# Rework of the tail of the last token product: order of the final sums, root, row scaling and output stores for the two token halves

A Trainium2 kernel in Tile, reviewed for correctness before it was run.

## The reference

~~~python
import jax, jax.numpy as jnp
from jax import lax
import numpy as np
D_MODEL = 2048
BATCH = 1
SEQ = 256
DEPTH = 2
N_MIXERS = 4
EPS = 1e-6
CHUNK = 64
RET_HEADS = 8
RET_DK = D_MODEL // RET_HEADS
RET_DV = 2 * RET_DK
RET_IN = 2 * RET_HEADS * RET_DK + 2 * RET_HEADS * RET_DV
ROPE_BASE = 10000.0
CONV_WIDTH = 3
GLA_HEADS = 4
GLA_DK = D_MODEL // 2 // GLA_HEADS
GLA_DV = D_MODEL // GLA_HEADS
GLA_GATE_RANK = 16
GLA_GATE_TAU = 16.0
GLA_IN = 2 * GLA_HEADS * GLA_DK + 2 * GLA_HEADS * GLA_DV + GLA_GATE_RANK
POOL_WINDOWS = (2, 4, 8, 16)
POOL_GROUPS = len(POOL_WINDOWS)
POOL_GROUP = D_MODEL // POOL_GROUPS
D_FF = -(-8 * D_MODEL // (3 * 256)) * 256
N_RET = (DEPTH + 3) // N_MIXERS
N_CONV = (DEPTH + 2) // N_MIXERS
N_GLA = (DEPTH + 1) // N_MIXERS
N_POOL = DEPTH // N_MIXERS
kernel_name = "interleaved_hybrid_ret_conv_gla_pool_adaln"
def rms_norm(x, gain=None):
    xf = x.astype(jnp.float32)
    y = xf * lax.rsqrt(jnp.mean(xf * xf, axis=-1, keepdims=True) + EPS)
    if gain is not None:
        y = y * gain.astype(jnp.float32)
    return y
def rope(t, cos, sin):
    t = t.astype(jnp.float32)
    half = t.shape[-1] // 2
    t1, t2 = t[..., :half], t[..., half:]
    return jnp.concatenate([t1 * cos - t2 * sin, t2 * cos + t1 * sin], axis=-1)
def chunked_gated_linear_attention(q, k, v, log_a):
    B, H, S, dk = q.shape
    dv = v.shape[-1]
    n = S // CHUNK
    def to_chunks(t):
        t = t.astype(jnp.float32)
        return t.reshape(t.shape[0], t.shape[1], n, CHUNK, t.shape[-1]).transpose(2, 0, 1, 3, 4)
    qc, kc, vc, gc = to_chunks(q), to_chunks(k), to_chunks(v), to_chunks(log_a)
    causal = jnp.tril(jnp.ones((CHUNK, CHUNK), dtype=bool))
    def step(state, inp):
        qi, ki, vi, gi = inp
        b = jnp.cumsum(gi, axis=-2)
        b_last = b[..., -1:, :]
        q_dec = qi * jnp.exp(b)
        k_dec = ki * jnp.exp(-b)
        scores = jnp.where(causal, jnp.einsum('bhid,bhjd->bhij', q_dec, k_dec), 0.0)
        o = jnp.einsum('bhij,bhjv->bhiv', scores, vi) + jnp.einsum('bhid,bhdv->bhiv', q_dec, state)
        k_carry = ki * jnp.exp(b_last - b)
        state = jnp.exp(b_last)[..., 0, :, None] * state + jnp.einsum('bhjd,bhjv->bhdv', k_carry, vi)
        return state, o
    state0 = jnp.zeros((B, H, dk, dv), jnp.float32)
    _, o = lax.scan(step, state0, (qc, kc, vc, gc))
    return o.transpose(1, 2, 0, 3, 4).reshape(B, H, S, dv)
def split_heads(t, n_heads):
    B, S, W = t.shape
    return t.reshape(B, S, n_heads, W // n_heads).transpose(0, 2, 1, 3)
def merge_heads(t):
    B, H, S, d = t.shape
    return t.transpose(0, 2, 1, 3).reshape(B, S, H * d)
def retention_mixer(h, cos, sin, w_in, w_out):
    B, S, _ = h.shape
    qk_w, v_w = RET_HEADS * RET_DK, RET_HEADS * RET_DV
    q, k, v, g = jnp.split(h @ w_in, [qk_w, 2 * qk_w, 2 * qk_w + v_w], axis=-1)
    q = rope(split_heads(q, RET_HEADS), cos, sin)
    k = rope(split_heads(k, RET_HEADS), cos, sin) * (RET_DK ** -0.5)
    v = split_heads(v, RET_HEADS)
    log_gamma = jnp.log1p(-jnp.exp2(-5.0 - jnp.arange(RET_HEADS, dtype=jnp.float32)))
    log_a = jnp.broadcast_to(log_gamma[None, :, None, None], (1, RET_HEADS, S, 1))
    o = rms_norm(chunked_gated_linear_attention(q, k, v, log_a))
    o = merge_heads(o).astype(h.dtype)
    return ((jax.nn.silu(g) * o) @ w_out).astype(h.dtype)
def short_conv_mixer(h, w_in, conv_w, w_out):
    S = h.shape[1]
    b_gate, c_gate, u = jnp.split(h @ w_in, 3, axis=-1)
    u = c_gate * u
    up = jnp.pad(u, ((0, 0), (CONV_WIDTH - 1, 0), (0, 0)))
    y = sum(conv_w[j] * up[:, j:j + S] for j in range(CONV_WIDTH))
    return ((b_gate * y) @ w_out).astype(h.dtype)
def gla_mixer(h, w_in, w_gate_up, b_gate, w_out):
    qk_w, v_w = GLA_HEADS * GLA_DK, GLA_HEADS * GLA_DV
    q, k, v, g, z = jnp.split(h @ w_in, [qk_w, 2 * qk_w, 2 * qk_w + v_w, 2 * qk_w + 2 * v_w], axis=-1)
    log_a = jax.nn.log_sigmoid((z @ w_gate_up + b_gate).astype(jnp.float32)) / GLA_GATE_TAU
    q = split_heads(q, GLA_HEADS).astype(jnp.float32) * (GLA_DK ** -0.5)
    o = chunked_gated_linear_attention(q, split_heads(k, GLA_HEADS), split_heads(v, GLA_HEADS),
                                       split_heads(log_a, GLA_HEADS))
    o = merge_heads(rms_norm(o)).astype(h.dtype)
    return ((jax.nn.silu(g) * o) @ w_out).astype(h.dtype)
def pool_mixer(h, w_group, scale):
    B, S, D = h.shape
    hf = h.astype(jnp.float32).reshape(B, S, POOL_GROUPS, POOL_GROUP)
    cs = jnp.concatenate([jnp.zeros((B, 1, POOL_GROUPS, POOL_GROUP), jnp.float32),
                          jnp.cumsum(hf, axis=1)], axis=1)
    t = jnp.arange(S)
    pooled = []
    for gi, win in enumerate(POOL_WINDOWS):
        start = jnp.maximum(t + 1 - win, 0)
        total = cs[:, 1:, gi] - cs[:, start, gi]
        count = (t + 1 - start).astype(jnp.float32)
        pooled.append(total / count[None, :, None])
    mixed = jnp.stack(pooled, axis=2) - hf
    y = jnp.einsum('bsgp,gpq->bsgq', mixed, w_group.astype(jnp.float32)).reshape(B, S, D)
    return (y * scale).astype(h.dtype)
def swiglu(h, w_in, w_out):
    a, b = jnp.split(h @ w_in, 2, axis=-1)
    return (jax.nn.silu(a) * b) @ w_out
def _normal(key, shape, scale):
    return jax.random.normal(key, shape, jnp.float32) * scale
def setup_inputs(seed: int = 0) -> dict:
    key = jax.random.key(seed)
    ks = jax.random.split(key, 20)
    D = D_MODEL
    return {
        "x": _normal(ks[0], (BATCH, SEQ, D), 1.0),
        "c": _normal(ks[1], (BATCH, D), 1.0),
        "positions": jnp.broadcast_to(jnp.arange(SEQ, dtype=jnp.int32), (BATCH, SEQ)),
        "w_mod": _normal(ks[2], (DEPTH, D, 6 * D), 0.5 * D ** -0.5),
        "b_mod": _normal(ks[3], (DEPTH, 6 * D), 0.02),
        "norm1_g": 1.0 + _normal(ks[4], (DEPTH, D), 0.02),
        "norm2_g": 1.0 + _normal(ks[5], (DEPTH, D), 0.02),
        "ret_w_in": _normal(ks[6], (N_RET, D, RET_IN), D ** -0.5),
        "ret_w_out": _normal(ks[7], (N_RET, RET_HEADS * RET_DV, D), (RET_HEADS * RET_DV) ** -0.5),
        "conv_w_in": _normal(ks[8], (N_CONV, D, 3 * D), D ** -0.5),
        "conv_w": _normal(ks[9], (N_CONV, CONV_WIDTH, D), CONV_WIDTH ** -0.5),
        "conv_w_out": _normal(ks[10], (N_CONV, D, D), D ** -0.5),
        "gla_w_in": _normal(ks[11], (N_GLA, D, GLA_IN), D ** -0.5),
        "gla_w_gate_up": _normal(ks[12], (N_GLA, GLA_GATE_RANK, GLA_HEADS * GLA_DK), GLA_GATE_RANK ** -0.5),
        "gla_b_gate": _normal(ks[13], (N_GLA, GLA_HEADS * GLA_DK), 0.02),
        "gla_w_out": _normal(ks[14], (N_GLA, GLA_HEADS * GLA_DV, D), (GLA_HEADS * GLA_DV) ** -0.5),
        "pool_w": _normal(ks[15], (N_POOL, POOL_GROUPS, POOL_GROUP, POOL_GROUP), POOL_GROUP ** -0.5),
        "pool_scale": 1.0 + _normal(ks[16], (N_POOL, D), 0.1),
        "ffn_w_in": _normal(ks[17], (DEPTH, D, 2 * D_FF), D ** -0.5),
        "ffn_w_out": _normal(ks[18], (DEPTH, D_FF, D), D_FF ** -0.5),
        "final_g": 1.0 + _normal(ks[19], (D,), 0.02),
    }
def reference(x, c, positions, w_mod, b_mod, norm1_g, norm2_g, ret_w_in, ret_w_out,
              conv_w_in, conv_w, conv_w_out, gla_w_in, gla_w_gate_up, gla_b_gate, gla_w_out,
              pool_w, pool_scale, ffn_w_in, ffn_w_out, final_g):
    half = RET_DK // 2
    inv_freq = jnp.power(ROPE_BASE, -jnp.linspace(0.0, 1.0, half, dtype=jnp.float32))
    ang = positions.astype(jnp.float32)[:, None, :, None] * inv_freq
    cos, sin = jnp.cos(ang), jnp.sin(ang)
    c_act = jax.nn.silu(c)
    for i in range(DEPTH):
        mod = (c_act @ w_mod[i] + b_mod[i])[:, None, :]
        sh1, sc1, g1, sh2, sc2, g2 = jnp.split(mod, 6, axis=-1)
        h = (rms_norm(x, norm1_g[i]) * (1.0 + sc1) + sh1).astype(x.dtype)
        m, j = i % N_MIXERS, i // N_MIXERS
        if m == 0:
            y = retention_mixer(h, cos, sin, ret_w_in[j], ret_w_out[j])
        elif m == 1:
            y = short_conv_mixer(h, conv_w_in[j], conv_w[j], conv_w_out[j])
        elif m == 2:
            y = gla_mixer(h, gla_w_in[j], gla_w_gate_up[j], gla_b_gate[j], gla_w_out[j])
        else:
            y = pool_mixer(h, pool_w[j], pool_scale[j])
        x = (x + g1 * y).astype(x.dtype)
        h = (rms_norm(x, norm2_g[i]) * (1.0 + sc2) + sh2).astype(x.dtype)
        x = (x + g2 * swiglu(h, ffn_w_in[i], ffn_w_out[i])).astype(x.dtype)
    return rms_norm(x, final_g).astype(x.dtype)
_drawn_inputs = setup_inputs
def setup_inputs(seed=0):
    import zlib
    import numpy as np
    out = dict(_drawn_inputs(seed))
    spreads = {}
    factors = {'norm1_g': 3.43, 'norm2_g': 6.381, 'final_g': 2.92}
    for name, (base, spread) in spreads.items():
        noise = np.random.default_rng([zlib.crc32(name.encode()), seed]).standard_normal(out[name].shape)
        drawn = base * np.exp(spread * noise) if base else spread * noise
        out[name] = __import__('jax').numpy.asarray(drawn.astype(out[name].dtype))
    for name, factor in factors.items():
        out[name] = (out[name] * factor).astype(out[name].dtype)
    return out
~~~

## The kernel before

This version passed the check below.

Parts that the change does not touch are left out, as marked.

~~~python
import math
from contextlib import ExitStack
import numpy as np
import concourse.bass as bass
import concourse.tile as tile
from concourse import mybir
from concourse._compat import with_exitstack
F32 = mybir.dt.float32
F32R = mybir.dt.float32r
I32 = mybir.dt.int32
AF = mybir.ActivationFunctionType
ALU = mybir.AluOpType
PSUM = bass.MemoryType.PSUM
P = 128
D = 2048
S = 256
KT = D // P
DEPTH = 2
EPS = 1e-6
HEADS = 8
DK = 256
DV = 512
DFF = 5632
FT = DFF // P
CONV_W = 3
ROPE_BASE = 10000.0
CHUNK = 2048
HALF = 1024
SPANS = (((0, 1), (0, 5)), ((2, 3), (0, 9)), ((0, 1), (5, 13)), ((4,), (0, 16)))
HEAD_ORDER = (4, 0, 2, 1, 5, 3, 6, 7)
ROW_STEPS = 2.0
START_RAWS = 4
LEAD = 6
ROOTS_AT, SPREAD_AT = 1, 3
LEAD_RET, LEAD_CONV, LEAD_FFN = 6, 4, 2
AHEAD = 2
MOD_LEAD = 64
MOST = 0.045
MOD_PRIO = -300
ADD_PRIO = -100
STEPS = (6, 26)
GAP_EVERY = 384
TOKEN_LAYERS = (1,)
PART_TILES = (20, 24)
IN_SEVENS = {0: (), 1: (2, 4, 6)}
OUT_SEVENS = {0: 3, 1: 4}
RAW_BUFS = 3
PART_BUFS = 4
ROW_AT = 64
HROWS = KT * 2 * (S + 2) + 2 * S
SCRATCH = 2048
Q0, K0, V0, G0 = 0, HEADS * DK, 2 * HEADS * DK, 2 * HEADS * DK + HEADS * DV
SH1, SC1, GT1, SH2, SC2, GT2 = range(6)
class Group:
# ... lines 55 to 64 left out
    def sevens(cols, ks):
        g = Group(cols, DV, ks)
        g.seven = True
        return g
    def blocks(self):
        if self.seven:
            (a, b), (c, d) = self.ks, self.cols
            return [(a, c, DV), (b, c, DV), (b, d, DV), (a, d, DV)]
        return [(k, c, w) for k in self.ks for c, w in self.items]
    def taken(self):
        return [(n, None, DV) for n in range(7)] if self.seven else self.blocks()
def ret_in_groups():
    qk, v = [], []
# ... lines 78 to 95 left out
def out_groups(parts, tail, lead):
# ... lines 97 to 102 left out
    return out
def halves(rows):
    n = rows // P // 2
    return [range(n), range(n, 2 * n)]
def head_rows():
# ... lines 108 to 118 left out
def ffn_token_groups(layer):
    n = KT // 2
    rows = [(2 * i, 2 * i + 1) for i in range(n)]
    tiles = DV // P
    ins, outs, at = [], [], 0
    for part, size in enumerate(PART_TILES):
        groups = []
        for j in range(at // tiles, (at + size) // tiles):
# ... lines 127 to 129 left out
            else:
                groups.append(token_group([j * DV, DFF + j * DV], rows, [rows[i] for i in IN_SEVENS[layer]]))
        ins.append(groups)
        pairs = [(at + 2 * i, at + 2 * i + 1) for i in range(size // 2)]
# ... lines 134 to 140 left out
        outs.append([])
        for half in range(2):
            c = half * 2 * DV
            outs[-1].append(token_group([c, c + DV], mixed, sevens))
        at += size
    return ins, outs
RET_SPANS, RET_HEADS = ret_in_groups()
FIRST_KS = SPANS[0][1][1]
RET_OUT = out_groups(head_rows(), DV // P, LEAD_RET)
CONV_IN = conv_in_groups()
CONV_OUT = out_groups([range(KT)], 1, LEAD_CONV)[0]
FFN_IN = ffn_in_groups()
FFN_OUT = out_groups(halves(DFF), 2, LEAD_FFN)
FFN_TOKENS = {layer: ffn_token_groups(layer) for layer in TOKEN_LAYERS}
# ... lines 155 to 181 left out
def laid_out(arrays):
    total = sum(w for _, _, g in in_use_order() for _, _, w in g.blocks())
    out = np.empty((total // CHUNK, P, CHUNK), np.float32)
    at = 0
    for key, i, g in in_use_order():
        assert not g.seven or at % CHUNK == 0
        for k, c, width in g.blocks():
            o = at % CHUNK
            out[at // CHUNK, :, o : o + width] = arrays[key][i, k * P : (k + 1) * P, c : c + width]
            at += width
    assert at == total and total % CHUNK == 0
    return out
def columns(v):
# ... lines 195 to 203 left out
def trunk(ctx: ExitStack, tc: tile.TileContext, x_in, c_in, pos_in, w_mod, cols_in, tab_in, row_in, w_all, out):
    nc = tc.nc
    const = ctx.enter_context(tc.tile_pool(name="const", bufs=1))
    work = ctx.enter_context(tc.tile_pool(name="work", bufs=2))
    wpool = ctx.enter_context(tc.tile_pool(name="wpool", bufs=PART_BUFS))
    pspool = ctx.enter_context(ExitStack())
    ps = [pspool.enter_context(tc.tile_pool(name="ps", bufs=8, space=PSUM))]
# ... lines 211 to 214 left out
    def tmp(tag, shape=(P, S), dtype=F32, pool=work, bufs=None):
        return pool.tile(list(shape), dtype, tag=tag, name=name(tag), bufs=bufs)
    ctx.enter_context(tc.manual_schedule(engines={mybir.EngineType.PE}))
    ones = const.tile([P, P], F32, tag="ones", name="ones")
    nc.vector.memset(ones, 1.0)
    x_all = const.tile([P, KT, S], F32, tag="x", name="x")
    x4 = [x_all[:, i : i + 4, :] for i in range(0, KT, 4)]
    x = [x_all[:, j, :] for j in range(KT)]
    n_cols = cols_in.shape[1]
    cols = const.tile([P, n_cols], F32, tag="cols", name="cols")
# ... lines 225 to 232 left out
    tab = const.tile([P, 1 + P], F32, tag="tab", name="tab")
    inv_freq, ident = tab[:, 0:1], tab[:, 1 : 1 + P]
    half = const.tile([P, 2], F32, tag="half", name="half")
    nc.vector.memset(half, -0.5)
    mod_a = [[const.tile([P, KT], F32, tag=f"a{l}{i}", name=f"a{l}{i}") for i in range(2)] for l in range(DEPTH)]
    mod_s = [[const.tile([P, KT], F32, tag=f"s{l}{i}", name=f"s{l}{i}") for i in range(2)] for l in range(DEPTH)]
    mod_g = [[const.tile([P, KT], F32, tag=f"g{l}{i}", name=f"g{l}{i}") for i in range(2)] for l in range(DEPTH)]
    def mod_raw(t, pool=wpool, bufs=RAW_BUFS):
        raw = pool.tile([P, CHUNK], F32, tag="raw", name=name("raw"), bufs=bufs)
        nc.sync.dma_start(raw, w_mod[t])
        return raw
    def modulation(layer, which, j):
        t = layer * 6 * KT + which * KT + j
        raw = mod_raw(t)
        total = tmp("msum", (P, 1), bufs=4)
        with tc.high_priority(offset=MOD_PRIO):
            nc.vector.scalar_tensor_tensor(raw, raw, 1.0, cb, op0=ALU.mult, op1=ALU.mult, accum_out=total)
        b = b_mod[:, t : t + 1]
        norm = 0 if which < SH2 else 1
        if which in (SC1, SC2):
            m = tmp("mcol", (P, 1), bufs=4)
            nc.gpsimd.tensor_scalar(m, total, b, 1.0, op0=ALU.add, op1=ALU.add)
            dst = mod_a[layer][norm][:, j : j + 1]
            nc.gpsimd.tensor_tensor(dst, m, gain[norm][layer][:, j : j + 1], op=ALU.mult)
        else:
            dst = (mod_s if which in (SH1, SH2) else mod_g)[layer][norm][:, j : j + 1]
            nc.gpsimd.tensor_tensor(dst, total, b, op=ALU.add)
    todo = []
    for layer in range(DEPTH):
# ... lines 262 to 284 left out
    for _, _, g in in_use_order():
        width = sum(w for _, _, w in g.blocks())
        for o in range(-at_col % HALF, width, HALF):
            i = (at_col + o) % CHUNK
# ... lines 289 to 295 left out
    def fetch():
        raw = wpool.tile([P, CHUNK], F32, tag="raw", name=name("raw"), bufs=RAW_BUFS)
        nc.sync.dma_start(raw, w_all[n_fetched[0]])
        n_fetched[0] += 1
        fetched.append(raw)
    def prepare(between=None):
# ... lines 302 to 317 left out
        hi = wpool.tile([P, HALF], F32R, tag="hi", name=name("hi"))
        lo = wpool.tile([P, HALF], F32R, tag="lo", name=name("lo"))
# ... lines 320 to 348 left out
    def bank(tag=None):
        tag = tag or (lanes.pop(0) if lanes else lane[0])
        return ps[0].tile([P, 2, S], F32, tag=tag, name=name("bank"))
# ... lines 352 to 379 left out
    def packed(g, act, base=0, before=None, between=None, banks=None):
# ... lines 381 to 396 left out
        return banks
    def flat(pt):
        return pt.rearrange("p a b -> p (a b)")
    def by_tokens(act, parts, banks, first, last):
        hi, lo = parts
        for t, pt in enumerate(banks):
            a = act[:, :, t * P : (t + 1) * P]
            nc.tensor.matmul(flat(pt), a[:, 0, :], hi, start=first, stop=False)
            nc.tensor.matmul(flat(pt), a[:, 0, :], lo, start=False, stop=False)
            nc.tensor.matmul(flat(pt), a[:, 1, :], hi, start=False, stop=last)
    def tokens(g):
        banks = [bank() for _ in range(2)]
# ... lines 409 to 442 left out
    def squares(acc, t, tag="acc"):
# ... lines 444 to 446 left out
        else:
            sq = tmp("sq", bufs=2)
            nc.scalar.activation(sq, t, AF.Square)
            nc.vector.tensor_tensor(acc, acc, sq, op=ALU.add)
        return acc
    def norm_sums(accs):
# ... lines 453 to 460 left out
    def norm_roots(pt, n):
        r = tmp("rs", (P, 2), bufs=4)
        nc.vector.tensor_scalar(r, pt[:, 0, 0:2], 1.0 / n, EPS, op0=ALU.mult, op1=ALU.add)
        r2 = tmp("rs", (P, 2), bufs=4)
        nc.gpsimd.tensor_tensor(r2, r, half, op=ALU.pow)
        return r2
    def norm_spread(r):
# ... lines 468 to 488 left out
    def modulated(h, j, rb, layer, norm):
# ... lines 490 to 492 left out
        if (layer, norm) == seven_rows.get("of") and j // 2 in seven_rows["pairs"]:
            if j == n:
                rows_of[n] = spool[0].tile([P, 2, S], F32, tag="full", name=name("full"), bufs=1)
# ... lines 496 to 498 left out
            if j > n:
                seven_rows[n] = seven_sums(rows_of.pop(n), f"rows{n}")
    def seven_sums(full, tag):
        (a11, a21), (a12, a22) = [[full[:, i, t * P : (t + 1) * P] for t in range(2)] for i in range(2)]
        s = spool[0].tile([P, 4, P], F32, tag="ssum", name=name("ssum"), bufs=1)
# ... lines 504 to 508 left out
        dst = spool[0].tile([P, 2, 4, P], F32R, tag=tag, name=name(tag), bufs=1)
# ... lines 510 to 512 left out
    hpool = ctx.enter_context(tc.tile_pool(name="hpool", bufs=1))
    cpool = ExitStack()
    cb = cpool.enter_context(tc.tile_pool(name="cpool", bufs=1)).tile([P, D], F32, tag="cb", name="cb")
    ROW, OPEN = 2 * S, 2 * (S + 2)
    h_all = hpool.tile([P, HROWS], F32R, tag="h", name="h")
# ... lines 518 to 527 left out
    def normed(accs, layer, norm, g):
# ... lines 529 to 535 left out
        def more(n):
            while made[0] < n:
                modulated(h[made[0]], made[0], root, layer, norm)
                made[0] += 1
        due_gap[0] = 0
        for k in g.ks:
            rows = [h_open[:, k, i, :] for i in range(2)]
            for c, pt in zip(g.cols, banks):
                hi, lo = take(g, k, c)
                nc.tensor.matmul(pt, hi, rows[0], start=k == 0, stop=False)
                nc.tensor.matmul(pt, hi, rows[1], start=False, stop=False)
                nc.tensor.matmul(pt, lo, rows[0], start=False, stop=k == KT - 1)
            if k == ROOTS_AT:
                r = norm_roots(norm_sums(accs), D)
            elif k == SPREAD_AT:
                root = tmp("rb", bufs=1)
                nc.scalar.copy(root, norm_spread(r))
            elif k > SPREAD_AT:
                more(min(k, made[0] + 2))
        more(KT)
        paced(len(g.cols) * len(g.ks))
        def total(pt, dst=None):
            end = tmp("end", (P, 1), bufs=2)
            nc.scalar.copy(end, pt[:, S : S + 1])
            t = tmp("low", bufs=3)
            nc.vector.tensor_tensor(t, pt[:, :S], root, op=ALU.mult)
            dst = tmp("sum", bufs=4) if dst is None else dst
            nc.scalar.activation(dst, t, AF.Identity, bias=end)
            return dst
        return [lambda dst=None, pt=pt: total(pt, dst) for pt in banks]
    def output(groups, act, which, last, after=None, base=None):
        layer, gate = which[0], mod_g[which[0]][which[1] == GT2]
# ... lines 568 to 589 left out
    with ExitStack() as inner:
        rm = inner.enter_context(tc.tile_pool(name="rmid", bufs=1))
        def angles():
            both = rm.tile([P, 2, S], I32, tag="pair8", name=name("angles"))
            pos, ang = both[:, 0, :], both[:, 1, :].bitcast(F32)
            nc.sync.dma_start(pos, pos_in.to_broadcast([P, S]))
            magic = 1.5 * 2.0**23
            two_pi = 2.0 * math.pi
# ... lines 598 to 624 left out
            return [
                angle, lambda: turns(0.0), lambda: rest_of(sin, 0.0),
                lambda: turns(0.25), lambda: rest_of(cos, math.pi / 2), functions,
            ]
        sin = rm.tile([P, S], F32, tag="sin", name="sin")
        cos = rm.tile([P, S], F32, tag="cos", name="cos")
        ahead = {}
        free, tag_of = [f"pair{n}" for n in range(10)], {}
        def rm_pair(key, dtype=F32):
            tag_of[key] = free.pop(0)
            return rm.tile([P, 2, 2, S], dtype, tag=tag_of[key], name=name("rm"))
# ... lines 636 to 648 left out
        with tc.tile_pool(name="start", bufs=1) as sp:
# ... lines 650 to 653 left out
            def reduced(which, k):
                if k < KT:
                    raw = raws_of.pop((which, k))
                    total = totals[which, k] = tmp("msum", (P, 1), bufs=4)
                    nc.vector.scalar_tensor_tensor(raw, raw, 1.0, cb, op0=ALU.mult, op1=ALU.mult, accum_out=total)
            def column(which, k):
                dst = (mod_a if which == SC1 else mod_s)[0][0][:, k : k + 1]
# ... lines 661 to 667 left out
            twos = rm.tile([P, 2, 2, S], F32, tag="pair9", name="twos")
            def norm_two(i):
                t = normed_x[i] = twos[:, i % 2]
                both = x4[i // 2][:, 2 * (i % 2) : 2 * (i % 2) + 2, :]
                nc.vector.tensor_tensor(t, both, rb.unsqueeze(1).to_broadcast([P, 2, S]), op=ALU.mult)
            def row(k):
                a, b = column(SC1, k), column(SH1, k)
# ... lines 675 to 677 left out
                nc.scalar.activation(h[k][:, 0, :], t, AF.Identity, bias=b, scale=a)
                return lambda: nc.vector.tensor_tensor(
                    h[k][:, 1, :], full, h[k][:, 0, :].bitcast(F32), op=ALU.subtract
                )
# ... lines 682 to 694 left out
            with tc.manual_schedule(engines={mybir.EngineType.DVE, mybir.EngineType.Activation}):
                c_row = sp.tile([1, D], F32, tag="raw", name=name("raw"), bufs=START_RAWS)
                nc.sync.dma_start(c_row, c_in)
                for i in range(4):
                    nc.sync.dma_start(x4[i], x_in[:, 4 * i : 4 * i + 4, :])
                loaded(SC1, 0)
                nc.sync.dma_start(cols, cols_in)
                nc.sync.dma_start(tab, tab_in[:, : 1 + P])
                loaded(SH1, 0)
                fetch()
                nc.scalar.activation(half, half, AF.Silu)
                nc.vector.memset(half, -0.5)
                eps = const.tile([P, 1], F32, tag="eps", name="eps")
                nc.vector.memset(eps, EPS)
# ... lines 709 to 716 left out
                def square(i):
                    both = rm.tile([P, 2, 2, S], F32, tag=f"pair{i}", name=name("sq"))
                    sq = [both[:, n] for n in range(2)]
                    for n in range(2):
                        nc.scalar.activation(sq[n], x4[i][:, 2 * n : 2 * n + 2, :], AF.Square)
                    return sq
                def added(a, b):
                    for n in range(2):
                        nc.vector.tensor_tensor(a[n], a[n], b[n], op=ALU.add)
                acc = square(0)
                for i in range(1, 4):
                    added(acc, square(i))
                for i in range(4):
                    silu(i)
# ... lines 731 to 733 left out
                gain_1 = const.tile([P, KT], F32, tag="gain1", name="gain1")
# ... lines 735 to 738 left out
                reduced(SH1, 0)
                mean = tmp("rs", (P, 2), bufs=4)
                nc.scalar.activation(mean, pt[:, 0, 0:2], AF.Identity, bias=eps, scale=1.0 / D)
                r = tmp("rs", (P, 2), bufs=4)
                nc.gpsimd.tensor_tensor(r, mean, half, op=ALU.pow)
                rb = tmp("rb", pool=sp, bufs=1)
                nc.scalar.copy(rb, norm_spread(r))
                norm_two(0)
                banks = [bank() for _ in range(8)]
                def before(k):
                    low = []
                    prepare(lambda: low.append(row(k)))
                    low[0]()
                pts = opening(RET_SPANS[0], before, both_reduced, banks)
# ... lines 753 to 757 left out
            for k in range(FIRST_KS, KT):
                at = (k - FIRST_KS) * ROW_STEPS
                due.append((at, lambda k=k: (row(k)(), ahead_of(k + 2))))
                due.append((at + ROW_STEPS / 3, lambda k=k: reduced(SC1, k + 1)))
                due.append((at + ROW_STEPS * 2 / 3, lambda k=k: after_scale(k)))
            for i, turn in enumerate(angles()):
                due.append((at + (i + 1) * 0.5, turn))
# ... lines 765 to 768 left out
            def span(g):
                n = sum(width for _, width in g.items) // (2 * P)
                return opening(g, lambda k: more(n), lambda k: more(n), [bank() for _ in range(n)])
            with tc.manual_schedule(engines={mybir.EngineType.DVE, mybir.EngineType.Activation}):
                for i, pt in enumerate(span(RET_SPANS[1])):
                    held((2 + i // 4, i % 4), pt)
                pts = span(RET_SPANS[2])
                for i, pt in enumerate(pts):
                    if i < 4:
                        held(divmod(i, 4), pt)
                    else:
                        due.append((step[0] + 0.2 * (i - 4), lambda i=i, pt=pt: held(divmod(i, 4), pt)))
                due.sort(key=lambda d: d[0])
                for i, pt in enumerate(span(RET_SPANS[3])):
                    ahead[4, i] = pt
# ... lines 784 to 786 left out
        rp = inner.enter_context(tc.tile_pool(name="rpool", bufs=1))
        def rope(s, tag):
# ... lines 789 to 795 left out
            dst = rp.tile([P, 2, 2, S], F32R, tag=tag, name=name(tag))
# ... lines 797 to 799 left out
        def gates(head):
# ... lines 801 to 803 left out
            for t, pt in enumerate(parts):
# ... lines 805 to 811 left out
                out.append(rp.tile([P, DV], F32, tag="sg", name=name("sg"), bufs=2))
                nc.scalar.activation(out[-1], flat(s), AF.Silu)
            if (head, 1) in tag_of:
                free.append(tag_of.pop((head, 1)))
            return out
        def values(head, g):
            v = rp.tile([P, 2, 2, DV], F32R, tag="v", name=name("v"))
            for t, pt in enumerate(tokens(g)):
                o = flat(pt)
                nc.scalar.copy(v[:, t, 0, :], o)
                nc.vector.tensor_tensor(v[:, t, 1, :], o, v[:, t, 0, :].bitcast(F32), op=ALU.subtract)
            return v
        def scores(head, q, k):
            decay = rp.tile([P, S], F32, tag="decay", name=name("decay"), bufs=1)
            nc.sync.dma_start(decay, tab_in[:, 1 + P + head * S : 1 + P + (head + 1) * S])
            both = []
            for jt in range(2):
                at = slice(jt * P, S)
# ... lines 830 to 842 left out
                sp = rp.tile([P, 2, n], F32R, tag=f"sp{jt}", name=name("sp"))
                split(sp, s, slice(0, n))
                both.append(sp)
            return both
        def mixed(head, both, v, sg):
            total = tmp("rs", (P, 2), bufs=4)
            os = [rp.tile([P, DV], F32, tag="o", name=name("o"), bufs=2) for _ in range(2)]
            def outputs():
                pts = [bank() for _ in range(2)]
                for t, pt in enumerate(pts):
                    for jt in range(t + 1):
                        a = both[jt][:, :, (t - jt) * P : (t - jt + 1) * P]
                        for x, y in ((0, 0), (0, 1), (1, 0)):
                            nc.tensor.matmul(
                                flat(pt), a[:, x, :], v[:, jt, y, :], start=jt + x + y == 0, stop=jt == t and x == 1
                            )
                    nc.scalar.activation(os[t], flat(pt), AF.Square, accum_out=total[:, t : t + 1])
                r = tmp("rs", (P, 2), bufs=4)
                nc.vector.tensor_scalar(r, total, 1.0 / DV, EPS, op0=ALU.mult, op1=ALU.add)
                root = tmp("rs", (P, 2), bufs=4)
                nc.gpsimd.tensor_tensor(root, r, half, op=ALU.pow)
                for t, pt in enumerate(pts):
                    nc.vector.scalar_tensor_tensor(
                        os[t], flat(pt), root[:, t : t + 1], sg[t], op0=ALU.mult, op1=ALU.mult
                    )
            def turned():
# ... lines 869 to 894 left out
        def projections(head):
            q = rope(pair(head, 0), "q")
            k = rope(pair(head, 1), "k")
            v = values(head, RET_HEADS[head][1])
            sp = scores(head, q, k)
            asides.extend(mixed(head, sp, v, gates(head)))
            since[0] = 0
        def ret_out(part, last):
            after = (lambda j: scaled_only(0, 1, j)) if last else None
            acc = output(RET_OUT[part], mid, (0, GT1), last, after, base=0)
            assert not asides
# ... lines 906 to 915 left out
    mpool = stage.enter_context(tc.tile_pool(name="mpool", bufs=1))
    def sums(g):
        (pt,) = product(g, h)
        return lambda dst=None: summed(pt, dst)
    def swiglu(layer, acc, after):
        n = FT // 2
        for part, groups in enumerate(FFN_IN):
            mid = [mpool.tile([P, 2, S], F32R, tag=f"mid{i}", name=name("mid")) for i in range(n)]
# ... lines 924 to 938 left out
        return acc
    acc = swiglu(0, acc, lambda j: scaled_only(1, 0, j))
    mid = [mpool.tile([P, 2, S], F32R, tag=f"mid{i}", name=name("mid")) for i in range(KT)]
    pending, done = [], 0
    for i, g in enumerate(CONV_IN):
        pending += [sums(g)] if i else normed(acc, 1, 0, g)
        while len(pending) >= 3:
# ... lines 946 to 960 left out
            done += 1
    acc = output(CONV_OUT, mid, (1, GT1), True, lambda j: scaled_only(1, 1, j))
    stage.close()
    cpool.close()
    pspool.close()
    assert not todo
    fpool = ctx.enter_context(tc.tile_pool(name="fpool", bufs=1))
    spool.append(fpool)
    ps[0] = ctx.enter_context(tc.tile_pool(name="ps2", bufs=4, space=PSUM))
    turn = [0]
    def triple(pt, a, parts, first, last):
        hi, lo = parts
        nc.tensor.matmul(flat(pt), a[:, 0, :], hi, start=first, stop=False, skip_group_check=True)
        nc.tensor.matmul(flat(pt), a[:, 0, :], lo, start=False, stop=False, skip_group_check=True)
        nc.tensor.matmul(flat(pt), a[:, 1, :], hi, start=False, stop=last, skip_group_check=True)
    def value(tag):
        return fpool.tile([P, DV], F32, tag=tag, name=name(tag), bufs=1)
    def token_products(steps, act, sums_of, then, closing=None):
        own, other = ("lane0", "lane1") if turn[0] % 2 else ("lane1", "lane0")
        turn[0] += 1
        x_banks = [[bank(own) for _ in range(2)] for _ in range(2)]
        m_banks, values = {}, None
        sevens = [g for g in steps if g.seven]
        for n, g in enumerate(steps):
            first, last = n == 0, n == len(steps) - 1
            if closing and n == len(steps) - 2:
                closing(steps[n:], act, x_banks)
                return
            if not g.seven:
                for k in g.ks:
                    for c, col in enumerate(g.cols):
                        parts = take(g, k, col, DV)
                        for t in range(2):
                            triple(
                                x_banks[c][t], act(k)[:, :, t * P : (t + 1) * P], parts,
                                first and k == g.ks[0], last and k == g.ks[-1],
                            )
# ... lines 998 to 1003 left out
            plan = [
                ("m1", a11), (x_banks[0][0], a12), (x_banks[1][0], s4), ("m6", s2), ("m7", s3), ("m5", s1),
                (x_banks[0][1], a22),
            ]
            for i, (to, a) in enumerate(plan):
# ... lines 1009 to 1017 left out
            if g is sevens[-1]:
                m1, m5, m6, m7 = [flat(m_banks[i]) for i in ("m1", "m5", "m6", "m7")]
                y11, y12, y21, y22 = values = [value(f"y{i}") for i in range(4)]
                nc.scalar.copy(y11, m1)
                nc.vector.tensor_tensor(y12, m6, y11, op=ALU.add)
# ... lines 1023 to 1025 left out
                if closing:
                    asides.extend(then(values, None, own))
                    since[0] = 0
        x11, x12, x21, x22 = [flat(x_banks[c][t]) for t in range(2) for c in range(2)]
        if values is None:
            values = [value(f"y{i}") for i in range(4)]
            finals = [lambda y=y, x=x: nc.scalar.copy(y, x) for y, x in zip(values, (x11, x12, x21, x22))]
        else:
            finals = [
                lambda y=y, x=x: nc.vector.tensor_tensor(y, x, y, op=ALU.add)
                for y, x in zip(values, (x11, x12, x21, x22))
            ]
        asides.extend(then(values, finals, own))
        since[0] = 0
    def turned_banks(pair, lane_tag, at):
# ... lines 1041 to 1047 left out
    def middle(values, finals, tag, at, mid, sums_of, also=None):
        a1, b1, a2, b2 = values
        def product_of(t):
            finals[2 * t]()
            finals[2 * t + 1]()
            a, b = values[2 * t], values[2 * t + 1]
            nc.scalar.activation(a, a, AF.Silu)
            nc.vector.tensor_tensor(b, b, a, op=ALU.mult)
        def turned():
            pts = [turned_banks((b1, b2), tag, 2 * i) for i in range(2)]
            for i, pt in enumerate(pts):
# ... lines 1059 to 1061 left out
                nc.vector.tensor_tensor(t[:, :, 1, :], pt, t[:, :, 0, :].bitcast(F32), op=ALU.subtract)
                if n in sums_of:
                    full = fpool.tile([P, 2, S], F32, tag="full", name=name("full"), bufs=1)
                    nc.scalar.copy(full, pt)
                    with tc.high_priority(offset=MOD_PRIO):
                        sums_of[n] = seven_sums(full, f"msums{list(sums_of).index(n)}")
        product_of(0)
        if also is None:
            return [(8, lambda: product_of(1)), (16, turned)]
        return [(8, lambda: product_of(1)), (8, lambda: x_turned(also, tag)), (8, turned)]
    def x_rows(i, t):
        return x4[i].rearrange("p a b -> p (a b)")[:, t * DV : (t + 1) * DV]
    def x_turned(i, tag):
        pts = [bank(tag) for _ in range(2)]
        for t, pt in enumerate(pts):
            for n in range(4):
                nc.tensor.transpose(flat(pt)[:, n * P : (n + 1) * P], x[4 * i + n][:, t * P : (t + 1) * P], ident)
        for t, pt in enumerate(pts):
            nc.scalar.copy(x_rows(i, t), flat(pt))
    def added(t, i, v, src=None):
        src = v if src is None else src
        nc.vector.tensor_tensor(v, src, gate_row[:, i * DV : (i + 1) * DV], op=ALU.mult)
        nc.vector.tensor_tensor(x_rows(i, t), x_rows(i, t), v, op=ALU.add)
    def squared(t, i, v):
        nc.scalar.activation(v, x_rows(i, t), AF.Square, accum_out=sums_sq[t][:, i : i + 1])
    def outputs(values, finals, half, last):
        def half_of(c):
            i = 2 * half + c
            for t in range(2):
                if finals:
                    finals[2 * t + c]()
            with tc.high_priority(offset=ADD_PRIO):
                for t in range(2):
                    v = values[2 * t + c]
                    added(t, i, v)
                    if last and finals:
                        squared(t, i, v)
                        nc.vector.tensor_tensor(
                            x_rows(i, t), x_rows(i, t), last_rows[0][:, i * DV : (i + 1) * DV], op=ALU.mult
                        )
        return [(8, lambda: half_of(0)), (8, lambda: half_of(1))]
    def last_products(steps, act, x_banks):
        parts = {}
        for g in steps:
            for k in g.ks:
                for c, col in enumerate(g.cols):
                    parts[k, c] = take(g, k, col, DV)
        ks = [k for g in steps for k in g.ks]
        values = [value(f"y{i}") for i in range(4)]
        roots = const.tile([P, 2, 4], F32, tag="roots", name="roots")
        orders = [[(k, c) for k in ks for c in range(2)], [(k, c) for c in range(2) for k in ks]]
        for t in range(2):
            early, mean, total, root = [roots[:, t, n : n + 1] for n in range(4)]
            sq = sums_sq[t]
            nc.vector.tensor_tensor(early, sq[:, 0:1], sq[:, 1:2], op=ALU.add)
            nc.vector.tensor_scalar(mean, early, 1.0 / D, EPS, op0=ALU.mult, op1=ALU.add)
            for k, c in orders[t]:
                triple(
                    x_banks[c][t], act(k)[:, :, t * P : (t + 1) * P], parts[k, c], False, k == ks[-1]
                )
            for c in range(2):
                v = values[2 * t + c]
                added(t, 2 + c, v, flat(x_banks[c][t]))
                squared(t, 2 + c, v)
                nc.vector.scalar_tensor_tensor(
                    (total, root)[c], sq[:, 2 + c : 3 + c], 1.0 / D, (mean, total)[c], op0=ALU.mult, op1=ALU.add
                )
            nc.gpsimd.tensor_tensor(root, root, half[:, 0:1], op=ALU.pow)
            for i in (0, 1):
                nc.scalar.activation(x_rows(i, t), x_rows(i, t), AF.Identity, scale=root)
            with tc.high_priority(offset=0 if t else ADD_PRIO):
                for i in (2, 3):
                    nc.vector.scalar_tensor_tensor(
                        x_rows(i, t), x_rows(i, t), root, last_rows[0][:, i * DV : (i + 1) * DV],
                        op0=ALU.mult, op1=ALU.mult,
                    )
            blocks = x_all.rearrange("p (i a) b -> p i (a b)", a=4)[:, :, t * DV : (t + 1) * DV]
            rows = out[t].rearrange("p (i b) -> p i b", b=DV)
            if t:
                nc.scalar.dma_start(rows[:, 0:2], blocks[:, 0:2])
                nc.sync.dma_start(rows[:, 2:3], blocks[:, 2:3])
                nc.sync.dma_start(rows[:, 3:4], blocks[:, 3:4])
            else:
                nc.sync.dma_start(rows[:, 0:2], blocks[:, 0:2])
                nc.sync.dma_start(rows[:, 2:4], blocks[:, 2:4])
    def swiglu_tokens(layer, acc):
        lanes[:] = ["lane0"] * 4 + ["lane1"] * 4 + ["lane0"] * 2
        ins, outs = FFN_TOKENS[layer]
        at = 0
        for part, size in enumerate(PART_TILES):
            mid = {}
            for n in range(size // 2):
                mid[at // 2 + n] = fpool.tile([P, 2, 2, S], F32R, tag=f"mids{n}", name=name("mids"), bufs=1)
            rows = lambda k: mid[k // 2][:, k % 2]
            flagged = [g.ks[0] for g in outs[part][0] if g.seven]
            mid_sums = dict.fromkeys(sorted(flagged))
            pending, done = [], at
            for g in ins[part]:
                if isinstance(g, list):
                    also = done // 4 - 1 if part == 0 else None
                    token_products(
                        g, lambda k: h[k], lambda k: seven_rows[k],
                        lambda v, f, tag, at=done, also=also: middle(v, f, tag, at, mid, mid_sums, also),
                    )
                    done += 4
                    continue
                pending += [sums(g)] if pending or done else normed(acc, layer, 1, g)
                while len(pending) >= 2:
                    a, b = pending[:2]
                    pending = pending[2:]
                    gate = value(f"y{done % 2}")[:, :S]
                    nc.scalar.activation(gate, a(), AF.Silu)
                    m = value(f"y{2 + done % 2}")[:, :S]
                    nc.vector.tensor_tensor(m, b(), gate, op=ALU.mult)
                    split(rows(done), m)
                    done += 1
            if part:
                last_rows.append(hpool.tile([P, D], F32, tag="h", name="lastrow"))
                nc.sync.dma_start(last_rows[0], row_in.to_broadcast([P, D]))
            for half, g in enumerate(outs[part]):
                token_products(
                    g, rows, lambda k: mid_sums[k],
                    lambda v, f, tag, half=half, part=part: outputs(v, f, half, part == 1),
                    last_products if part and half else None,
                )
            at += size
    seven_rows.update(of=(1, 1), pairs=IN_SEVENS[1])
    dpool = ctx.enter_context(tc.tile_pool(name="dpool", bufs=1, space=bass.MemoryType.DRAM))
    gate_row = fpool.tile([P, D], F32, tag="grow", name="grow")
    last_rows = []
    sums_sq = [const.tile([P, 4], F32, tag=f"sumsq{t}", name=f"sumsq{t}") for t in range(2)]
    gate_turned = tmp("sq", (P, P), bufs=2)
    pt = bank("lane0")
    nc.tensor.transpose(pt[:KT, 0, :P], mod_g[1][1], ident)
    nc.scalar.copy(gate_turned[:KT, :], pt[:KT, 0, :P])
    gate_dram = dpool.tile([KT, P], F32, tag="gdram", name="gdram")
    nc.sync.dma_start(gate_dram, gate_turned[:KT, :])
    nc.sync.dma_start(gate_row, gate_dram.rearrange("(o a) b -> o (a b)", o=1).to_broadcast([P, D]))
    swiglu_tokens(1, acc)
def kernel(**inputs):
    import concourse.bacc as bacc
    from concourse.bass_utils import run_bass_kernel_spmd
    a = {k: np.asarray(v) for k, v in inputs.items()}
    arrays = {
        "x_in": np.ascontiguousarray(a["x"][0].T.reshape(KT, P, S).transpose(1, 0, 2)),
# ... lines 1207 to 1219 left out
    aps = {
        k: nc.dram_tensor(k, v.shape, mybir.dt.from_np(v.dtype), kind="ExternalInput").ap() for k, v in arrays.items()
    }
    out = nc.dram_tensor("out", (2, P, D), F32, kind="ExternalOutput").ap()
    with tile.TileContext(nc) as tc:
        trunk(
            tc,
# ... lines 1227 to 1233 left out
~~~

## The change

The change shortens the end of the kernel, where `last_products` adds the last two column blocks, forms the mean-square root for each token half and stores the normalized rows. The steps become small helpers (`summed_up`, `finished`, `both_finished`), and the critical Vector work is placed in a manually scheduled region so that the root is reached with little in front of it. The first half's last two scaled blocks and their store are kept in `late` and issued inside the second half's region, where the Vector engine would otherwise wait for the final square. The stores of the second half are also reordered so that block 2 leaves first.

~~~diff
--- before.py
+++ after.py
@@ -1118,33 +1118,43 @@
             for k, c in orders[t]:
                 triple(
                     x_banks[c][t], act(k)[:, :, t * P : (t + 1) * P], parts[k, c], False, k == ks[-1]
                 )
-            for c in range(2):
-                v = values[2 * t + c]
-                added(t, 2 + c, v, flat(x_banks[c][t]))
-                squared(t, 2 + c, v)
+            blocks = x_all.rearrange("p (i a) b -> p i (a b)", a=4)[:, :, t * DV : (t + 1) * DV]
+            rows = out[t].rearrange("p (i b) -> p i b", b=DV)
+            def summed_up(c, sq=sq, mean=mean, total=total, root=root):
                 nc.vector.scalar_tensor_tensor(
                     (total, root)[c], sq[:, 2 + c : 3 + c], 1.0 / D, (mean, total)[c], op0=ALU.mult, op1=ALU.add
                 )
-            nc.gpsimd.tensor_tensor(root, root, half[:, 0:1], op=ALU.pow)
+            def finished(i, t=t, root=root):
+                nc.vector.scalar_tensor_tensor(
+                    x_rows(i, t), x_rows(i, t), root, last_rows[0][:, i * DV : (i + 1) * DV], op0=ALU.mult, op1=ALU.mult
+                )
+            def both_finished():
+                for i in (2, 3):
+                    finished(i)
+            added(t, 2, values[2 * t], flat(x_banks[0][t]))
+            squared(t, 2, values[2 * t])
+            summed_up(0)
+            with tc.manual_schedule(engines={mybir.EngineType.DVE}):
+                added(t, 3, values[2 * t + 1], flat(x_banks[1][t]))
+                squared(t, 3, values[2 * t + 1])
+                if t:
+                    late()
+                summed_up(1)
+                nc.gpsimd.tensor_tensor(root, root, half[:, 0:1], op=ALU.pow)
+                if t:
+                    both_finished()
             for i in (0, 1):
                 nc.scalar.activation(x_rows(i, t), x_rows(i, t), AF.Identity, scale=root)
-            with tc.high_priority(offset=0 if t else ADD_PRIO):
-                for i in (2, 3):
-                    nc.vector.scalar_tensor_tensor(
-                        x_rows(i, t), x_rows(i, t), root, last_rows[0][:, i * DV : (i + 1) * DV],
-                        op0=ALU.mult, op1=ALU.mult,
-                    )
-            blocks = x_all.rearrange("p (i a) b -> p i (a b)", a=4)[:, :, t * DV : (t + 1) * DV]
-            rows = out[t].rearrange("p (i b) -> p i b", b=DV)
             if t:
+                nc.sync.dma_start(rows[:, 2:3], blocks[:, 2:3])
                 nc.scalar.dma_start(rows[:, 0:2], blocks[:, 0:2])
-                nc.sync.dma_start(rows[:, 2:3], blocks[:, 2:3])
                 nc.sync.dma_start(rows[:, 3:4], blocks[:, 3:4])
             else:
                 nc.sync.dma_start(rows[:, 0:2], blocks[:, 0:2])
-                nc.sync.dma_start(rows[:, 2:4], blocks[:, 2:4])
+                stored = lambda rows=rows, blocks=blocks: nc.sync.dma_start(rows[:, 2:4], blocks[:, 2:4])
+                late = lambda both=both_finished, stored=stored: (both(), stored())
     def swiglu_tokens(layer, acc):
         lanes[:] = ["lane0"] * 4 + ["lane1"] * 4 + ["lane0"] * 2
         ins, outs = FFN_TOKENS[layer]
         at = 0
~~~

## The check

The check is the build for the chip, then a run in the instruction-level simulator with its race detector on. The run must end, and the outputs must be finite and agree with the reference within bounds. The ways it can end:

A. it passes
B. a data race: two accesses to the same memory (SBUF, PSUM or DRAM) that nothing orders, a PSUM bank conflict among them
C. a semaphore race: a wait that different increments can meet, or an increment or clear that is not ordered with a wait and can change what the wait sees
D. deadlock or hang: instructions wait on each other for ever, whether the build finds the cycle, the simulator stops, or the run times out
E. NaN or inf turns up in an output or on the way
F. wrong values: finite, but they differ from the reference by more than the check allows
G. a read of memory that was never written or still holds another tile's data, or an access out of bounds
H. the build refuses the kernel: no space, an operand or instruction that the hardware rules do not allow, or a check of the builder such as low-precision accumulation
I. the chip stops the program with an error

## The review, before the run

**Deferred work of the first half (least trust).** At t=0 the code saves `late = lambda both=both_finished, stored=stored: (both(), stored())`. The default argument pins the t=0 function object, but its body is `for i in (2, 3): finished(i)`. There `finished` is a free variable of `last_products`, looked up when the body runs.

At t=1, `def finished(i, t=t, root=root)` rebinds that name before `late()` is called. `late()` therefore calls the t=1 `finished`, whose defaults are t=1 and `roots[:, 1, 3:4]`.

The Vector order traced at t=1 is:
1. `added(1, 2)`, then `summed_up(0)`, which writes `total`, column 2 of `roots[:, 1]`.
2. `added(1, 3)`.
3. `late()`: two `scalar_tensor_tensor` on `x_rows(2, 1)` and `x_rows(3, 1)`, with `roots[:, 1, 3:4]` as the scalar.
4. `summed_up(1)`, the first write of `roots[:, 1, 3:4]`.
5. The `pow` on GpSimd.
6. `both_finished()`, which scales the same two blocks again.

Step 3 reads a column that nothing has written. Columns 0, 1 and 2 of `roots[:, 1]` have writers by then, so the tile has a slot, but column 3 does not. No earlier writer means no read-after-write edge. The region is `manual_schedule(engines={mybir.EngineType.DVE})`, so the scheduler cannot move the read behind step 4.

`roots` is a `const` tile with its own tag and bufs=1, so its bytes most likely never belonged to another tile and hold NaN. The product puts NaN in all of `x_rows(2, 1)` and `x_rows(3, 1)`. Step 6 multiplies by a good root and NaN remains; the stores of `rows[:, 2:3]` and `rows[:, 3:4]` carry it out. If the bytes did belong to an earlier tile, the read would be refused instead.

**Second consequence.** The t=0 blocks 2 and 3 are never scaled by root or `last_rows`. `stored` has its own `rows` and `blocks` pinned, so it sends unnormalized t=0 data. Even with finite garbage in the root, half the columns of both token halves would be wrong.

**Other closures.** `summed_up` pins `sq`, `mean`, `total` and `root`, and is called in its own trip. The direct `both_finished()` at t=1 gets the right `finished`. `late` is only called under `if t:`, after t=0 has assigned it.

**Sum for the root.** `mean` includes EPS and blocks 0 and 1; `summed_up(0)` adds block 2 into `total`; `summed_up(1)` adds block 3 into `root`. This is the old arithmetic, and `root` is then raised to -0.5 in place.

**PSUM.** The triples and their start/stop flags are unchanged. `added(t, 2 + c, values[2 * t + c], flat(x_banks[c][t]))` reads the same banks as before, and Tile orders those reads behind the matmuls.

**Races.** `squared(1, 2)` and `squared(1, 3)` read the x rows on ScalarE before the stray multiply overwrites them. Those write-after-read pairs are traced and get waits. The deferred store reads t=0 rows after `added`, and the t=1 stores follow the last writes. The x slices of the two halves are disjoint.

**Deadlock.** The Vector order needs earlier matmuls, squares and Vector results, and the `pow` on GpSimd, which itself needs the earlier `summed_up(1)`. PE stays in trace order and takes nothing from the new region. `summed_up(1)` waits for `squared(t, 3)`, which waits for an earlier `added`. No cycle is visible.

**Build.** Operand shapes are the old ones: [P,1] scalars, [P,512] rows and three-dimensional store patterns. No new tile is allocated, so space does not change. A manual Vector region nested in the PE one was already used earlier in the kernel.

The remaining doubt is how the unwritten read is reported: as NaN appearing in an instruction or output, or as the read itself.

Chances: A 3%, B 1%, C 1%, D 2%, E 50%, F 4%, G 37%, H 2%, I 0%.

Forecast: E

## The result

The version read memory that it had not written, or went out of bounds.

~~~text
RuntimeError: Attempt to read data for sbuf tensor roots_23874 (id: 3955) accessed memory that's uninitialized
~~~

## The repair

A later version passed the same check. Against the failing version:

~~~diff
--- before.py
+++ after.py
@@ -1123,19 +1123,19 @@
             rows = out[t].rearrange("p (i b) -> p i b", b=DV)
             def summed_up(c, sq=sq, mean=mean, total=total, root=root):
                 nc.vector.scalar_tensor_tensor(
                     (total, root)[c], sq[:, 2 + c : 3 + c], 1.0 / D, (mean, total)[c], op0=ALU.mult, op1=ALU.add
                 )
             def finished(i, t=t, root=root):
                 nc.vector.scalar_tensor_tensor(
                     x_rows(i, t), x_rows(i, t), root, last_rows[0][:, i * DV : (i + 1) * DV], op0=ALU.mult, op1=ALU.mult
                 )
-            def both_finished():
+            def both_finished(finished=finished):
                 for i in (2, 3):
                     finished(i)
             added(t, 2, values[2 * t], flat(x_banks[0][t]))
             squared(t, 2, values[2 * t])
             summed_up(0)
             with tc.manual_schedule(engines={mybir.EngineType.DVE}):
                 added(t, 3, values[2 * t + 1], flat(x_banks[1][t]))
                 squared(t, 3, values[2 * t + 1])
                 if t:
~~~

## Why

**The cause.** Three lines make the fault together. At t=0 the code keeps work for later with `late = lambda both=both_finished, stored=stored: (both(), stored())`. The kept function is `def both_finished():`, whose body calls `finished(i)`. The name `finished` is not a parameter of `both_finished`. It is a local of `last_products`, and Python looks it up when the body runs.

On trip t=1, `def finished(i, t=t, root=root)` runs first and rebinds that name. Its defaults are now t=1 and `roots[:, 1, 3:4]`. Only afterwards does `late()` run. The pinned `both` is the t=0 function, but it calls the t=1 `finished`.

**The order of events on trip t=1.**
1. `early` and `mean` write columns 0 and 1 of `roots[:, 1]`.
2. `summed_up(0)` writes `total`, column 2.
3. `late()` issues two `scalar_tensor_tensor` on `x_rows(2, 1)` and `x_rows(3, 1)`, with `root`, column 3, as the scalar.
4. `summed_up(1)` writes column 3 for the first time.
5. The `pow` on GpSimd turns it into the root.

Step 3 reads column 3 before step 4 writes it. Column 3 had been written on trip t=0, but only in `roots[:, 0]`. The read has no earlier writer to wait for. It stands before the write in code order, so the tracked write-after-read edge and the manual Vector order both keep it first. The tool stops at that read: "Attempt to read data for sbuf tensor roots_23874 (id: 3955) accessed memory that's uninitialized".

**What else the same lookup breaks.** The t=0 blocks 2 and 3 are never multiplied by their root and `last_rows`, yet `stored`, whose operands are pinned, sends them out. The t=1 blocks 2 and 3 are scaled twice, once in `late()` and once in `both_finished()`. The run stopped before any of this could show as values, so these follow from the code only.

**The repair.** The one changed line is `def both_finished(finished=finished):`. The default is evaluated when the function is defined, so the function kept in `late` calls the `finished` of its own trip. On trip t=1, `late()` then scales `x_rows(2, 0)` and `x_rows(3, 0)` by `roots[:, 0, 3:4]`, which the t=0 `summed_up(1)` and `pow` have written.

The repair cures the fault. The early read of column 3 is gone, the t=0 store again follows its scaling, and the t=1 blocks are scaled once. It writes no filler value into `roots`. The later version passed the same check, values included.

The other lines of the change needed no repair and stay as they were: the helper `summed_up`, the Vector region, the new order of the t=1 stores, and the pinned `stored`.

**Not settled.** The message names the tensor, not the column, the instruction or the trip. That it was the first of the two stray multiplies follows from the code order, not from the text.

## On a chip

The code says it would do harm: the t=0 blocks 2 and 3 would be stored unscaled, and the t=1 blocks 2 and 3 would be scaled by whatever column 3 held and then scaled again. The first of these does not depend on what the unwritten bytes hold. This rests on the code alone; no run on a chip is shown.

## The review in hindsight

The review named the cause, line by line, and chose the wrong letter. The deciding step was right: "There `finished` is a free variable of `last_products`, looked up when the body runs", followed by the Vector order that puts the read of `roots[:, 1, 3:4]` before `summed_up(1)`.

The step that lost the letter is "The product puts NaN in all of `x_rows(2, 1)` and `x_rows(3, 1)`". It assumed that the unwritten bytes would be handed over as NaN and that the failure would be counted at the product. The question was how the kernel fails first. In the review's own order the read of a column "that nothing has written" comes before any product, and case G names exactly that read.

The review saw the choice in "how the unwritten read is reported" and gave G 37%, but let the consequence outrank the event. Its section on the deferred work tied a refusal to "If the bytes did belong to an earlier tile"; the tool refused the read as uninitialized.

The review's findings on the `summed_up` pins and on the root's arithmetic agree with the repaired version, which keeps those lines and passes.

## What to carry to other kernels

When work from one loop trip is kept in a closure and issued in a later trip, list every name the body uses, including helper functions, and check that each one the loop rebinds is bound when the closure is made. Pinning the outer function is not enough if its body calls another function that the loop redefines. For each operand the late call really uses, find its first writer in code order: a read placed before that write gets no wait for it and takes unwritten bytes. When forecasting the failure, count the first bad event, which here was the read itself and not the values it would have produced.
